# A change to a kernel

A Trainium2 kernel in Tile. Each change is traced through the code before it is run; then its result is given, and at the end why.

## The inputs

From the reference program:

~~~python
D_MODEL = 1024
BATCH = 1
SEQ = 2048
DEPTH = 1
MIX_WIDTH = D_MODEL
ATTN_WIDTH = MIX_WIDTH // 2
HEAD_DIM = 64
N_HEADS = ATTN_WIDTH // HEAD_DIM
SSM_WIDTH = MIX_WIDTH - ATTN_WIDTH
SSM_GROUP = 16
N_SSM_GROUPS = SSM_WIDTH // SSM_GROUP
STATE_DIM = 64
Q_BLOCK = 128
D_FF = ((8 * D_MODEL // 3 + 127) // 128) * 128
CONV_WIDTH = 3
IN_COLS = 3 * ATTN_WIDTH + N_HEADS + SSM_WIDTH
N_MOD = 6
EPS = 1e-6
NEG_INF = -1e30
kernel_name = "fox_s5_hymba_convffn_adaln"
_drawn_inputs = setup_inputs
def setup_inputs(seed: int = 0) -> dict:
    key = jax.random.key(seed)
    ks = jax.random.split(key, 26)
    f32 = jnp.float32
    nrm = lambda k, shp, s: jax.random.normal(k, shp, f32) * s
    L, D, G, P, C = DEPTH, D_MODEL, N_SSM_GROUPS, STATE_DIM, SSM_GROUP
    a_im_base = math.pi * jnp.arange(P, dtype=f32)
    return {
        "x": nrm(ks[0], (BATCH, SEQ, D), 1.0),
        "c": nrm(ks[1], (BATCH, D), 1.0),
        "w_ada": nrm(ks[2], (L, D, N_MOD * D), 0.5 * D ** -0.5),
        "b_ada": nrm(ks[3], (L, N_MOD * D), 0.02),
        "g_mix": 1.0 + nrm(ks[4], (L, D), 0.02),
        "w_in": nrm(ks[5], (L, D, IN_COLS), D ** -0.5),
        "b_fgate": 3.0 + nrm(ks[6], (L, N_HEADS), 0.5),
        "a_re": -0.5 + nrm(ks[7], (L, G, P), 0.01),
        "a_im": a_im_base + nrm(ks[8], (L, G, P), 0.01),
        "log_dt": jax.random.uniform(ks[9], (L, G), f32, math.log(1e-3), math.log(1e-1)),
        "ssm_b_re": nrm(ks[10], (L, G, P, C), (2 * C) ** -0.5),
        "ssm_b_im": nrm(ks[11], (L, G, P, C), (2 * C) ** -0.5),
        "ssm_c_re": nrm(ks[12], (L, G, C, P), (2 * P) ** -0.5),
        "ssm_c_im": nrm(ks[13], (L, G, C, P), (2 * P) ** -0.5),
        "d_skip": nrm(ks[14], (L, G, C), 1.0),
        "w_glu": nrm(ks[15], (L, G, C, C), C ** -0.5),
        "b_glu": nrm(ks[16], (L, G, C), 0.02),
        "g_attn_out": 1.0 + nrm(ks[17], (L, ATTN_WIDTH), 0.02),
        "g_ssm_out": 1.0 + nrm(ks[18], (L, SSM_WIDTH), 0.02),
        "w_out": nrm(ks[19], (L, MIX_WIDTH, D), MIX_WIDTH ** -0.5),
        "g_ffn": 1.0 + nrm(ks[20], (L, D), 0.02),
        "w_up": nrm(ks[21], (L, D, 2 * D_FF), D ** -0.5),
        "conv_w": nrm(ks[22], (L, CONV_WIDTH, D_FF), CONV_WIDTH ** -0.5),
        "conv_b": nrm(ks[23], (L, D_FF), 0.02),
        "w_down": nrm(ks[24], (L, D_FF, D), D_FF ** -0.5),
        "g_final": 1.0 + nrm(ks[25], (D,), 0.02),
    }
def setup_inputs(seed=0):
    import zlib
    import numpy as np
    out = dict(_drawn_inputs(seed))
    spreads = {}
    factors = {'g_mix': 8.0,
     'a_re': 64.0,
     'a_im': 27.464,
     'log_dt': 34.68,
     'ssm_b_re': 37.496,
     'ssm_b_im': 41.488,
     'ssm_c_re': 35.288,
     'ssm_c_im': 40.336,
     'b_glu': 8.0,
     'g_attn_out': 25.982,
     'g_ssm_out': 24.509,
     'g_ffn': 8.0,
     'conv_b': 23.362,
     'g_final': 7.878}
    for name, (base, spread) in spreads.items():
        noise = np.random.default_rng([zlib.crc32(name.encode()), seed]).standard_normal(out[name].shape)
        drawn = base * np.exp(spread * noise) if base else spread * noise
        out[name] = __import__('jax').numpy.asarray(drawn.astype(out[name].dtype))
    for name, factor in factors.items():
        out[name] = (out[name] * factor).astype(out[name].dtype)
    return out
~~~

## The kernel

This version passes the check below. Parts that the changes do not touch are left out, as marked.

~~~python
import itertools
import math
from contextlib import ExitStack, contextmanager
import numpy as np
import concourse.bass as bass
import concourse.tile as tile
from concourse import mybir
from concourse.masks import make_identity
from concourse._compat import with_exitstack
F32 = mybir.dt.float32
F32R = mybir.dt.float32r
BF16 = mybir.dt.bfloat16
# ... lines 13 to 16 left out
PSUM = bass.MemoryType.PSUM
DRAM = bass.MemoryType.DRAM
P = 128
S = 2048
D = 1024
KT = D // P
NB = 4
TB = S // NB
H = 8
NG = 32
NPAIR = NG // 2
DFF = 2816
# ... lines 29 to 35 left out
XB = 6
OPD = 0
RT = 1
# ... lines 39 to 56 left out
    for cc, (c0, n) in enumerate(((1024, 256), (1280, 256), (1536, 264), (1800, 256))):
# ... lines 58 to 60 left out
class Weights:
# ... lines 62 to 93 left out
    def get_kept(self, off, n):
# ... lines 95 to 104 left out
        self.nc.scalar.copy(hi[:, :n], raw[:, :n])
        return hi, lo
@with_exitstack
def hybrid_layer(ctx, tc, x, c_t, w_ada, b_col, gains, w_flat, bf_row, a_re, a_im, log_dt,
                 sb_re, sb_im, sc_re, sc_im, dskip, glu, bglu, conv, out):
    nc = tc.nc
    V, A, G, T, Q = nc.vector, nc.scalar, nc.gpsimd, nc.tensor, nc.sync
    const = ctx.enter_context(tc.tile_pool(name="const", bufs=1))
    wpool = ctx.enter_context(tc.tile_pool(name="w", bufs=2))
    small = ctx.enter_context(tc.tile_pool(name="small", bufs=4))
# ... lines 115 to 130 left out
    ones = const.tile([P, 1], F32, name="ones")
    G.memset(ones, 1.0)
# ... lines 133 to 146 left out
    bcol = const.tile([P, 48], F32, name="bcol")
    Q.dma_start(bcol, b_col)
    ct = const.tile([P, 8], F32, name="ct")
    Q.dma_start(ct, c_t)
    mod = {k: const.tile([P, 8], F32, name=f"mod_{k}") for k in ("gm", "sm", "tm", "gf", "sf", "tf")}
    ss_att = const.tile([P, 4 * NB], F32, name="ss_att")
    r_x = ct
# ... lines 154 to 164 left out
        V.tensor_scalar(out=i, in0=v.bitcast(I32), scalar1=1, scalar2=None, op0=ALU.logical_shift_right)
        V.tensor_scalar(out=i, in0=i, scalar1=-1.0, scalar2=RSQRT_MAGIC, op0=ALU.mult, op1=ALU.add)
# ... lines 167 to 175 left out
    sil = const.tile([P, 8], F32, name="sil")
    A.activation(sil, ct, AF.Tanh, scale=0.5)
    V.tensor_scalar(out=sil, in0=sil, scalar1=1.0, scalar2=0.5, op0=ALU.add, op1=ALU.mult)
    V.tensor_tensor(out=sil, in0=sil, in1=ct, op=ALU.mult)
    def dt(name, shape):
        return dram.tile(shape, F32, name=name)
    qb_d = [dt(f"qb{b}", [H, 2, 64, TB]) for b in range(NB)]
    kb_d = [dt(f"kb{b}", [H, 2, 64, TB]) for b in range(NB)]
    cum_d = dt("cum", [2, H, S])
    v_d = [dt(f"v{b}", [4, P, H, 2, 64]) for b in range(NB)]
    u_d = dt("u_d", [S, 512])
    att_d = [dt(f"att{b}", [4, P, TB]) for b in range(NB)]
    ssm_d = [dt(f"ssm{b}", [TB, 512]) for b in range(NB)]
# ... lines 189 to 194 stand in the diff
    vfu_slots, qk_slots, out_slots, up_slots, dn_slots = [], [], [], [], []
    for _, n, _, kn in _in_slots():
        vfu_slots.append((off, n * kn, n)); off += P * n * kn
    for _ in range(8):
        qk_slots.append((off, 1024)); off += P * 1024
    for _ in range(8):
        out_slots.append((off, 1024)); off += P * 1024
# ... lines 202 to 208 left out
    def opened(stack, name, **kw):
        return stack.enter_context(tc.tile_pool(name=name, reuse_waits="tile", **kw))
# ... lines 211 to 214 left out
    vq_psum = opened(vqp_ctx, "vq_ps", bufs=1, space=PSUM, side="right")
    in_ctx = ExitStack()
    qs_psum = in_ctx.enter_context(tc.tile_pool(name="qs_ps", bufs=1, space=PSUM))
    in_ps = in_ctx.enter_context(tc.tile_pool(name="in_ps", bufs=1, space=PSUM))
    xp = in_ctx.enter_context(tc.tile_pool(name="x", bufs=3))
    st = in_ctx.enter_context(tc.tile_pool(name="stage", bufs=2))
    def proj_ps():
        return in_ps.tile([P, 512], F32, name="proj_ps", tag="proj", bufs=4)
    def misc_ps():
        return in_ps.tile([P, 512], F32, name="misc_ps", tag="misc", bufs=1)
    def prep_ps():
        return in_ps.tile([P, 512], F32, name="prep_ps", tag="prep", bufs=1)
    def vq_ps():
        return vq_psum.tile([P, 512], F32, name="vq_ps", tag="vq", bufs=1)
    def pair_ps(pool):
        n = itertools.count()
        return lambda: vq_ps() if next(n) % 2 else pool.tile([P, 512], F32, name="qs_ps", tag="qs", bufs=1)
# ... lines 232 to 248 left out
    def ada_first(between):
        ps_fns = (vq_ps, lambda: qs_psum.tile([P, TB], F32, name="ada_ps", tag="qs", bufs=1))
        for hf in range(2):
            cols, js = slice(hf * TB, (hf + 1) * TB), slice(hf * 4, hf * 4 + 4)
            ps = ps_fns[hf]()
            for k in range(KT):
                nm = "h_lo" if hf == 0 else "h_hi"
                wt = hp.tile([P, TB], F32, name="wada", tag=nm, bufs=9)
                Q.dma_start(wt, w_ada[1, k, :, cols])
                T.matmul(ps[0:1, :], lhsT=sil[:, k : k + 1], rhs=wt, start=(k == 0), stop=(k == KT - 1))
            between(hf)
            row = ap_.tile([P, D], F32, name="ada_acc", tag="ada_acc", bufs=2)[:, 0:TB]
            A.copy(row[0:1, :], ps[0:1, :])
            pc = prep_ps()
            for j in range(4):
                T.matmul(pc[:, j : j + 1], lhsT=row[0:1, j * P : (j + 1) * P], rhs=ones[0:1, 0:1], start=True, stop=True)
            gm = mod["gm"][:, js]
            V.tensor_tensor(out=gm, in0=pc[:, 0:4], in1=bcol[:, 8 + hf * 4 : 12 + hf * 4], op=ALU.add)
            V.scalar_tensor_tensor(out=gm, in0=gm, scalar=1.0, in1=gain[:, js], op0=ALU.add, op1=ALU.mult)
    def ada_acc(sec, E):
        acc = ap_.tile([P, D], F32, name="ada_acc", tag="ada_acc", bufs=2)
        for k in range(KT):
            wt = xp.tile([P, D], F32, name="wada", tag="xt", bufs=XB)
            Q.dma_start(wt, w_ada[sec, k])
            if k == 0:
                E.tensor_scalar(out=acc, in0=wt, scalar1=sil[:, 0:1], scalar2=None, op0=ALU.mult)
            else:
                E.scalar_tensor_tensor(out=acc, in0=wt, scalar=sil[:, k : k + 1], in1=acc, op0=ALU.mult, op1=ALU.add)
        return acc
    def ada_col(acc, ps_fn, sec, dst, j0=0, n=8):
        ps = ps_fn()
        for j in range(n):
            T.matmul(ps[:, j : j + 1], lhsT=acc[:, j * P : (j + 1) * P], rhs=ones[:, 0:1], start=True, stop=True)
        c0 = sec * 8 + j0
        V.tensor_tensor(out=dst, in0=ps[:, 0:n], in1=bcol[:, c0 : c0 + n], op=ALU.add)
    def fold_gain(dst, g0):
        V.scalar_tensor_tensor(out=dst, in0=dst, scalar=1.0, in1=gain[:, g0 : g0 + 8], op0=ALU.add, op1=ALU.mult)
    sq_pool = [xp]
    def sum_squares(acc, first, src, cols, eng, tmp=None):
        if first:
            A.activation(acc[:, cols], src, AF.Square)
        else:
            sq = sq_pool[-1].tile([P, TB], F32, name="sq", tag="sq", bufs=2)[:, cols] if tmp is None else tmp
            A.activation(sq, src, AF.Square)
            eng.tensor_tensor(out=acc[:, cols], in0=acc[:, cols], in1=sq, op=ALU.add)
    def sq_acc():
        return sq_pool[-1].tile([P, TB], F32, name="sq_acc", tag="sq_acc", bufs=2)
    def token_sums(ps, acc, s0, n):
        for i in range(n):
            T.matmul(ps[:, i : i + 1], lhsT=acc[:, (s0 + i) * P : (s0 + i + 1) * P], rhs=ones[:, 0:1],
                     start=True, stop=True)
    def over_channels(ps, r, n):
        for i in range(n):
            T.transpose(ps[:, i * P : (i + 1) * P], r[:, i : i + 1].broadcast_to([P, P]), ident)
    def norm_sums(acc, ps_fn, late=False):
        ps = ps_fn()
        token_sums(ps, acc, 0, 4)
        return rsqrt_mean(ps[:, 0:4], 4, D, late)
    def norm_factor(acc, ps_fn, direct=False, late=False):
        return spread(norm_sums(acc, ps_fn, late), ps_fn, direct)
    def spread(r, ps_fn, direct=False):
        ps = ps_fn()
        over_channels(ps, r, 4)
        if direct:
            return ps
        rt = sq_pool[-1].tile([P, TB], F32, name="rt", tag="rt", bufs=RT)
        A.copy(rt, ps)
        return rt
    def h_parts():
        return [hp.tile([P, TB], F32R, name=f"h_{nm}", tag=f"h_{nm}", bufs=9) for nm in ("hi", "lo")]
    def split_h(f, shift=None, parts=None):
        hi, lo = parts or h_parts()
        if shift is None:
            A.copy(hi, f)
            V.tensor_tensor(out=lo, in0=f, in1=hi.bitcast(F32), op=ALU.subtract)
        else:
            A.activation(hi, f, AF.Identity, bias=shift)
            V.scalar_tensor_tensor(out=lo, in0=f, scalar=shift, in1=hi.bitcast(F32), op0=ALU.add, op1=ALU.subtract)
# ... lines 327 to 329 left out
    def modulate(rows, rt, scale, shift, keep=None):
        res = []
        for k in range(KT):
            f = h_f()
            V.scalar_tensor_tensor(out=f, in0=rows[k // 2][:, k % 2], scalar=scale[:, k : k + 1], in1=rt,
                                   op0=ALU.mult, op1=ALU.mult)
            if keep is not None:
                Q.dma_start(keep[k], f)
            res.append(split_h(f, shift[:, k : k + 1]))
        return res
    def load_x(b):
        rows, acc = [], sq_acc()
        for j in range(4):
            xt = xp.tile([P, 2, TB], F32, name="xt", tag="xt", bufs=XB)
            Q.dma_start(xt, x[b, j])
# ... lines 345 to 354 stand in the diff
        for k in range(KT):
            hi, lo = h_parts()
            f, sc = rows[k // 2][:, k % 2], mod["gm"][:, k : k + 1]
            A.activation(hi, f, AF.Copy, scale=sc)
            V.scalar_tensor_tensor(out=lo, in0=f, scalar=sc, in1=hi.bitcast(F32), op0=ALU.mult, op1=ALU.subtract)
            res.append((hi, lo))
        return res
    sm_hl = [st.tile([P, 8], F32R, name=f"sm_{nm}", bufs=1) for nm in ("hi", "lo")]
    bf2 = st.tile([P, H], F32, name="bf2", bufs=1)
    cmask = st.tile([P, 16], F32, name="cmask", bufs=1)
    V.reduce_max(out=cmask, in_=ident.rearrange("k (r c) -> k c r", r=8), axis=AX.X)
    def u_shifts(wu):
        A.copy(sm_hl[0], mod["sm"])
        V.tensor_tensor(out=sm_hl[1], in0=mod["sm"], in1=sm_hl[0].bitcast(F32), op=ALU.subtract)
        for cc in (2, 3):
# ... lines 370 to 372 left out
            for k in range(KT):
                wh, wl = (t[:, (k % 4) * n : (k % 4 + 1) * n] for t in sl[k // 4])
                lh, ll = (t[:, k : k + 1].broadcast_to([P, P]) for t in sm_hl)
                for j, (lt, rt) in enumerate(((lh, wh), (lh, wl), (ll, wh))):
                    T.matmul(ps[:, 0:n], lhsT=lt, rhs=rt, start=(k == 0 and j == 0), stop=(k == KT - 1 and j == 2))
            c0 = 8 if cc == 2 else 0
            if cc == 2:
                V.tensor_tensor(out=bf2, in0=ps[:, 0:8], in1=bf, op=ALU.add)
            t = st.tile([P, 256], F32, name="ust", tag="ust").rearrange("p (g c) -> p g c", c=16)
            V.tensor_tensor(out=t, in0=ps[:, c0 : c0 + 256].rearrange("p (g c) -> p g c", c=16),
                            in1=cmask.unsqueeze(1).broadcast_to([P, 16, 16]), op=ALU.mult)
# ... lines 384 to 392 left out
    def token_rows(pss, h, s0, sl, n):
        for k in range(KT):
            hi, lo = h[k]
            wh, wl = sl[k // 4]
            c0 = (k % 4) * n
            for i, ps in enumerate(pss):
                ts = slice((s0 + i) * P, (s0 + i + 1) * P)
                lh, ll = hi[:, ts], lo[:, ts]
                for j, (lt, rt) in enumerate(((lh, wh), (lh, wl), (ll, wh))):
# ... lines 402 to 408 stand in the diff
            pss = [proj_ps() for _ in range(4)] if (b, cc) in ((2, 2),) else [None] * 4
            if pss[0] is not None:
                token_rows(pss, h, 0, sl, n)
            for s, ps in enumerate(pss):
                if ps is None:
                    ps = proj_ps()
# ... lines 415 to 424 stand in the diff
                copy(ust, ps[:, c0 : c0 + 256])
                t0 = b * TB + s * P
                Q.dma_start(u_d[t0 : t0 + P, (cc - 2) * 256 : (cc - 1) * 256], ust)
        return h
    def proj_qkv(b, h, vq_ps, hook=None, each=iter(())):
        def qk(ms):
            ws = [weights.get(*qk_slots[m]) for m in ms]
            pss = [vq_ps() for _ in ms]
            for k in range(KT):
                hi, lo = h[k]
                for (wh, wl), ps in zip(ws, pss):
                    a, bb = wh[:, k * P : (k + 1) * P], wl[:, k * P : (k + 1) * P]
                    for i, (lt, rt) in enumerate(((a, hi), (a, lo), (bb, hi))):
                        mark[0] = T.matmul(ps, lhsT=lt, rhs=rt, start=(k == 0 and i == 0), stop=(k == KT - 1 and i == 2))
            for m, ps in zip(ms, pss):
# ... lines 440 to 442 left out
                A.activation(hi, ps, AF.Copy, scale=sc)
# ... lines 444 to 456 left out
        for cc in range(2):
            sl = [weights.get(*vfu_slots[cc * 2 + kh][:2]) for kh in range(2)]
            for s in range(4):
                ps = vq_ps()
# ... lines 461 to 463 left out
                A.copy(vst[:, :, 0, :], pv)
# ... lines 465 to 475 left out
        V.tensor_scalar(out=xx, in0=src, scalar1=88.0, scalar2=-170.0, op0=ALU.min, op1=ALU.max)
        V.tensor_scalar(out=n, in0=xx, scalar1=LOG2E, scalar2=MAGIC, op0=ALU.mult, op1=ALU.add)
        V.tensor_scalar(out=n, in0=n, scalar1=MAGIC, scalar2=None, op0=ALU.subtract)
        V.scalar_tensor_tensor(out=r, in0=n, scalar=-LN2_HI, in1=xx, op0=ALU.mult, op1=ALU.add)
        V.scalar_tensor_tensor(out=r, in0=n, scalar=-LN2_LO, in1=r, op0=ALU.mult, op1=ALU.add)
        cs = [1.0 / 5040, 1.0 / 720, 1.0 / 120, 1.0 / 24, 1.0 / 6, 0.5, 1.0]
        V.tensor_scalar(out=p, in0=r, scalar1=cs[0], scalar2=cs[1], op0=ALU.mult, op1=ALU.add)
# ... lines 483 to 485 left out
        V.tensor_tensor(out=p, in0=p, in1=r, op=ALU.mult)
        V.tensor_scalar(out=p, in0=p, scalar1=1.0, scalar2=None, op0=ALU.add)
        V.tensor_scalar(out=e, in0=n, scalar1=0.5, scalar2=MAGIC, op0=ALU.mult, op1=ALU.add)
        V.tensor_scalar(out=e, in0=e, scalar1=MAGIC, scalar2=None, op0=ALU.subtract)
        V.tensor_tensor(out=n, in0=n, in1=e, op=ALU.subtract)
# ... lines 491 to 496 left out
    bf = const.tile([P, H], F32, name="bf")
    Q.dma_start(bf, bf_row)
    f_all = st.tile([P, 16, H], F32, name="f_all", bufs=1)
    def forget():
        shp = [P, P]
        slots = [t[:, i * P : (i + 1) * P] for t in (xp.tile([P, D], F32, name="fg", tag="xt", bufs=XB) for _ in range(2))
                 for i in range(8)]
        def tl(nm, d=F32):
            return slots.pop().bitcast(d) if d != F32 else slots.pop()
        off_m = tl("off_m")
        G.memset(off_m, 1.0)
        ov = off_m.rearrange("p (h t) -> p h t", h=H)
        G.affine_select(out=ov, in_=ov, pattern=[[-16, H], [0, 16]], compare_op=ALU.is_ge, fill=0.0, base=0,
                        channel_multiplier=1)
# ... lines 511 to 519 stand in the diff
        V.reciprocal(out=q, in_=q)
        V.tensor_tensor(out=q, in0=q, in1=e, op=ALU.mult)
        V.tensor_tensor(out=s2, in0=q, in1=q, op=ALU.mult)
        V.tensor_scalar(out=y, in0=s2, scalar1=1.0 / 17, scalar2=1.0 / 15, op0=ALU.mult, op1=ALU.add)
        for m in (13, 11, 9, 7, 5, 3, 1):
            V.tensor_tensor(out=y, in0=y, in1=s2, op=ALU.mult)
            V.tensor_scalar(out=y, in0=y, scalar1=1.0 / m, scalar2=None, op0=ALU.add)
        V.scalar_tensor_tensor(out=y, in0=y, scalar=-2.0, in1=q, op0=ALU.mult, op1=ALU.mult)
        V.scalar_tensor_tensor(out=y, in0=z, scalar=0.0, in1=y, op0=ALU.min, op1=ALU.add)
        ps = misc_ps()
# ... lines 530 to 532 left out
        V.tensor_tensor_scan(out=cum, data0=ones.broadcast_to([P, P]), data1=lf, initial=0.0, op0=ALU.mult, op1=ALU.add)
        ps2 = misc_ps()
# ... lines 535 to 537 left out
        V.tensor_scalar(out=cum, in0=cum, scalar1=offs, scalar2=-1.0, op0=ALU.add, op1=ALU.mult)
        chi, clo = tl("hi", F32R), tl("lo", F32R)
        V.tensor_copy(chi, cum)
        V.tensor_tensor(out=clo, in0=cum, in1=chi.bitcast(F32), op=ALU.subtract)
# ... lines 542 to 547 left out
        V.tensor_scalar(out=n, in0=w, scalar1=2.0 / math.pi, scalar2=MAGIC, op0=ALU.mult, op1=ALU.add)
        V.tensor_scalar(out=n, in0=n, scalar1=MAGIC, scalar2=None, op0=ALU.subtract)
# ... lines 550 to 557 left out
        V.tensor_scalar(out=r, in0=r, scalar1=0.8, scalar2=-0.8, op0=ALU.min, op1=ALU.max)
        V.tensor_tensor(out=r2, in0=r, in1=r, op=ALU.mult)
        V.tensor_scalar(out=sp, in0=r2, scalar1=1.0 / 362880, scalar2=-1.0 / 5040, op0=ALU.mult, op1=ALU.add)
# ... lines 561 to 563 left out
        V.tensor_tensor(out=sp, in0=sp, in1=r, op=ALU.mult)
        V.tensor_scalar(out=cp, in0=r2, scalar1=-1.0 / 3628800, scalar2=1.0 / 40320, op0=ALU.mult, op1=ALU.add)
# ... lines 566 to 568 left out
        V.tensor_scalar(out=q, in0=n, scalar1=0.25, scalar2=MAGIC, op0=ALU.mult, op1=ALU.add)
        V.tensor_scalar(out=q, in0=q, scalar1=MAGIC, scalar2=-4.0, op0=ALU.subtract, op1=ALU.mult)
        V.tensor_tensor(out=q, in0=q, in1=n, op=ALU.add)
        V.tensor_scalar(out=q, in0=q, scalar1=2.0, scalar2=-2.0, op0=ALU.min, op1=ALU.max)
        V.scalar_tensor_tensor(out=t, in0=q, scalar=-1.0, in1=q, op0=ALU.mult, op1=ALU.max)
        V.tensor_scalar(out=n, in0=t, scalar1=-1.0, scalar2=2.0, op0=ALU.mult, op1=ALU.add)
        V.tensor_tensor(out=q, in0=q, in1=n, op=ALU.mult)
        V.tensor_scalar(out=t, in0=t, scalar1=-1.0, scalar2=1.0, op0=ALU.mult, op1=ALU.add)
        V.tensor_tensor(out=sn, in0=q, in1=cp, op=ALU.mult)
        V.tensor_tensor(out=n, in0=t, in1=sp, op=ALU.mult)
        V.tensor_tensor(out=sn, in0=sn, in1=n, op=ALU.add)
        V.tensor_tensor(out=cn, in0=t, in1=cp, op=ALU.mult)
        V.tensor_tensor(out=n, in0=q, in1=sp, op=ALU.mult)
        V.tensor_tensor(out=cn, in0=cn, in1=n, op=ALU.subtract)
# ... lines 583 to 590 left out
    def ssm_tables(pp):
        misc_ps = prep_ps
# ... lines 593 to 609 left out
        V.tensor_tensor(out=zr, in0=ar, in1=dtt, op=ALU.mult)
        V.tensor_tensor(out=zi, in0=ai, in1=dtt, op=ALU.mult)
# ... lines 612 to 618 left out
        V.tensor_tensor(out=lr[:, 1, :], in0=e1, in1=wc, op=ALU.mult)
        V.tensor_tensor(out=li[:, 1, :], in0=e1, in1=ws, op=ALU.mult)
        for m in (1, 2, 4):
            fr = lr[:, m : m + 1, :].broadcast_to([P, m, NPAIR])
            fi = li[:, m : m + 1, :].broadcast_to([P, m, NPAIR])
            cmul(V, lr[:, m + 1 : 2 * m + 1, :], li[:, m + 1 : 2 * m + 1, :], lr[:, 1 : m + 1, :], li[:, 1 : m + 1, :],
                 fr, fi, t8[:, 0:m, :])
        V.tensor_tensor(out=r8, in0=e1, in1=e1, op=ALU.mult)
        V.tensor_tensor(out=r8, in0=r8, in1=r8, op=ALU.mult)
        V.tensor_tensor(out=r8, in0=r8, in1=r8, op=ALU.mult)
        nr, den, fr, fi = tl("nr"), tl("den"), tl("fr"), tl("fi")
        V.tensor_scalar(out=nr, in0=lr[:, 1, :], scalar1=1.0, scalar2=None, op0=ALU.subtract)
        ni = li[:, 1, :]
        V.tensor_tensor(out=den, in0=ar, in1=ar, op=ALU.mult)
        V.tensor_tensor(out=t4, in0=ai, in1=ai, op=ALU.mult)
        V.tensor_tensor(out=den, in0=den, in1=t4, op=ALU.add)
        V.reciprocal(out=den, in_=den)
        V.tensor_tensor(out=fr, in0=nr, in1=ar, op=ALU.mult)
        V.tensor_tensor(out=t4, in0=ni, in1=ai, op=ALU.mult)
        V.tensor_tensor(out=fr, in0=fr, in1=t4, op=ALU.add)
        V.tensor_tensor(out=fr, in0=fr, in1=den, op=ALU.mult)
        V.tensor_tensor(out=fi, in0=ni, in1=ar, op=ALU.mult)
        V.tensor_tensor(out=t4, in0=nr, in1=ai, op=ALU.mult)
        V.tensor_tensor(out=fi, in0=fi, in1=t4, op=ALU.subtract)
        V.tensor_tensor(out=fi, in0=fi, in1=den, op=ALU.mult)
# ... lines 644 to 663 left out
        for j in range(8):
            A.copy(lrr[:, j, :], lr[:, 7 - j, :])
            A.copy(lir[:, j, :], li[:, 7 - j, :])
# ... lines 667 to 669 left out
        for i0, tr_, ti_ in ((3, pl_re, pl_im), (7, ph_re, ph_im)):
            G.memset(tr_[:, :, 0:1], 1.0)
            G.memset(ti_[:, :, 0:1], 0.0)
            for i in range(4):
                m = 1 << i
                shp = [P, NPAIR, m]
                cmul(V, tr_[:, :, m : 2 * m], ti_[:, :, m : 2 * m], tr_[:, :, 0:m], ti_[:, :, 0:m],
                     wr[i + i0].unsqueeze(2).broadcast_to(shp), wi[i + i0].unsqueeze(2).broadcast_to(shp), pt8[:, :, 0:m])
        def batches(marks):
# ... lines 679 to 681 left out
            for q in range(4):
                with tc.issue_after(marks[q].ins):
                    qs = slice(4 * q, 4 * q + 4)
                    td = tab_d[q].rearrange("q p n -> p q n")
                    def powers(t, n):
                        return t.rearrange("p m q -> p q m")[:, qs, :].unsqueeze(3).broadcast_to([P, 4, n, 16])
                    def coef(t, n):
                        return t[:, qs, :].unsqueeze(2).broadcast_to([P, 4, n, 16])
                    rt = tl("rt", [P, 2, 16, 16])
# ... lines 691 to 694 left out
                    cmul(V, e_re, e_im, coef(bbr, 8), coef(bbi, 8), powers(lrr, 8), powers(lir, 8),
                         rt.rearrange("p q a b -> p (q a b)").rearrange("p (q m c) -> p q m c", q=4, m=8))
                    for r0 in range(0, 4, 2):
# ... lines 698 to 700 left out
                        hr_, hi_, lr_, li_ = (t[:, ps_, :].unsqueeze(d).broadcast_to(shp)
                                              for t, d in ((ph_re, 3), (ph_im, 3), (pl_re, 2), (pl_im, 2)))
                        cmul(V, c_t_, s_t_, hr_, hi_, lr_, li_, rt)
                        G.dma_start(td[:, r0 : r0 + 2, 256:512], c_t_.rearrange("p q a b -> p q (a b)"))
                        G.dma_start(td[:, r0 : r0 + 2, 512:768], s_t_.rearrange("p q a b -> p q (a b)"))
                    for half in range(2):
                        ps = misc_ps()
# ... lines 708 to 715 left out
                        V.tensor_tensor(out=dg, in0=ident[0:16, 0:16].unsqueeze(1).broadcast_to([16, 4, 16]),
                                        in1=dsq.unsqueeze(2).broadcast_to([16, 4, 16]), op=ALU.mult)
# ... lines 718 to 721 left out
                    for pr in range(4):
                        wb = tl("wb", [P, 2 * P])
                        ps = misc_ps()
                        for a, e in enumerate((e_re, e_im)):
                            T.transpose(ps[:, a * P : (a + 1) * P], e[:, pr].rearrange("p j c -> p (j c)"), ident)
                        A.copy(wb, ps[:, 0 : 2 * P])
                        Q.dma_start(td[:, pr, 0:256], wb)
                    for a, f in enumerate((f_re, f_im)):
                        c0 = 768 + a * P
                        Q.dma_start(td[:, :, c0 : c0 + P], f[:, :, 1:9, :].rearrange("p q m c -> p q (m c)"))
        return batches
    def ssm(sp, sps):
        hb = sp.tile([P, NG], F32, name="hb", bufs=1)
        Q.dma_start(hb, bglu)
        V.tensor_scalar(out=hb, in0=hb, scalar1=0.5, scalar2=None, op0=ALU.mult)
# ... lines 737 to 739 left out
        def stage_a(p, vin):
# ... lines 741 to 752 left out
            csb = cs.unsqueeze(1).broadcast_to([P, 2, 256])
            snb = sn.unsqueeze(1).broadcast_to([P, 2, 256])
            ps = sps.tile([P, 512], F32, name="in_ps", tag="in", bufs=1)
            c0 = (p % 4) * 32
            for kb in range(2):
                uc = sp.tile([P, 2, 8, 16], F32, name="uc", tag="uc")
                A.copy(uc, vin[kb][:, :, c0 : c0 + 32].rearrange("k j (g c) -> k g j c", g=2))
                for g in range(2):
# ... lines 761 to 769 stand in the diff
                for g in range(2):
                    T.matmul(ss[g * 64 : (g + 1) * 64, a * 256 : (a + 1) * 256], lhsT=wb[:, a, g * 64 : (g + 1) * 64],
                             rhs=ug[:, g, :], start=True, stop=True)
            sv = ss.rearrange("p (a k) -> p a k", a=2)
            m1 = sp.tile([P, 2, 256], F32, name="m1", tag="m1")
            m2 = sp.tile([P, 2, 256], F32, name="m2", tag="m2")
            V.tensor_tensor(out=m1, in0=sv, in1=csb, op=ALU.mult)
# ... lines 777 to 780 left out
            for a in range(2):
                V.tensor_tensor_scan(out=gg[:, a], data0=r8[:, p : p + 1].broadcast_to([P, 256]), data1=m1[:, a],
# ... lines 783 to 789 left out
            return ft, ttg, glt, ug, hs
        def stage_b(p, vout, ft, ttg, glt, ug, hs):
            yp = sps.tile([P, 512], F32, name="y_ps", tag="y", bufs=1)
            for g in range(2):
                yo = yp[:, g * 256 : (g + 1) * 256]
                T.matmul(yo, lhsT=ttg[:, g, :], rhs=ug[:, g, :], start=True, stop=False)
# ... lines 796 to 798 left out
            A.activation(y2, yp, AF.Square, scale=math.sqrt(0.044715))
            V.scalar_tensor_tensor(out=y2, in0=y2, scalar=1.0, in1=yp, op0=ALU.add, op1=ALU.mult)
            A.activation(y2, y2, AF.Tanh, scale=math.sqrt(2.0 / math.pi))
# ... lines 802 to 808 left out
            for g in range(2):
                A.activation(th[:, g * 256 : (g + 1) * 256], gp[:, g * 256 : (g + 1) * 256], AF.Tanh, scale=0.25,
# ... lines 811 to 813 left out
            c0 = (p % 4) * 32
# ... lines 815 to 819 left out
            for kb in range(2):
                A.activation(vout[kb][:, :, c0 : c0 + 32].rearrange("k t (g c) -> k g t c", g=2),
                             pt[:, kb * 256 : (kb + 1) * 256].rearrange("k (g t c) -> k g t c", g=2, t=8), AF.Copy, scale=0.25)
        vin = vout = None
        pend = None
        for p in range(NPAIR + 1):
# ... lines 826 to 835 left out
            if pend is not None:
# ... lines 837 to 840 left out
                if pp_ % 4 == 3:
                    cols = slice((pp_ // 4) * P, (pp_ // 4 + 1) * P)
                    for kb in range(2):
                        for hf in range(2):
                            dst = ssm_d[kb * 2 + hf][:, cols].rearrange("(k j) c -> k j c", j=8)
                            Q.dma_start(dst, vout[kb][hf * 64 : (hf + 1) * 64])
            pend = nxt
    def att_max(b, h):
# ... lines 849 to 861 left out
        def part(ch, s):
# ... lines 863 to 867 left out
            to = mx[:, s, ch : ch + 1]
            if ch == b:
                sc = ps[:, 0 : (s + 1) * P]
                V.tensor_tensor_reduce(out=sc, in0=sc, in1=mask_q[:, (3 - s) * P :], scale=1.0, scalar=3.0 * NEG,
                                       op0=ALU.add, op1=ALU.max, accum_out=to)
            else:
                V.reduce_max(out=to, in_=ps[:, 0:n], axis=AX.X)
# ... lines 875 to 898 left out
    def att_main(b, h, qa, qb, ka):
        o_ps = att_ps.tile([P, 512], F32, name="o_ps", tag="o", bufs=1)
        acc = [att_pool.tile([P, TB], F32, name=f"acc{j}", tag=f"acc{j}", bufs=1) for j in range(2 if b else 1)]
        state = {"first": True, "held": None, "kb": None, "vt": None, "acc": [False, False]}
        def part(ch, i):
# ... lines 904 to 911 left out
            c0 = min(i * P, 256) if ch == b else 0
# ... lines 913 to 925 left out
            if e0 > c0:
                G.memset(pf[:, c0:e0], 0.0)
            A.activation(pf[:, e0:], ps[:, e0:], AF.Exp)
            A.copy(ph[:, cs], pf[:, cs])
# ... lines 930 to 933 left out
            if not state["acc"][j]:
                eng.tensor_copy(acc[j], pf)
                state["acc"][j] = True
            else:
                eng.tensor_tensor(out=acc[j][:, cs], in0=acc[j][:, cs], in1=pf[:, cs], op=ALU.add)
# ... lines 939 to 945 left out
        def fin():
# ... lines 947 to 955 left out
            A.copy(at[mine], o_ps[other])
            V.tensor_tensor(out=at[mine], in0=o_ps[mine], in1=at[mine], op=ALU.add)
            if b > 0:
                V.tensor_tensor(out=acc[0], in0=acc[0], in1=acc[1], op=ALU.add)
            A.copy(sums[mine], acc[0][other])
            V.tensor_tensor(out=sums[mine], in0=sums[mine], in1=acc[0][mine], op=ALU.add)
# ... lines 962 to 969 left out
            A.copy(rx.rearrange("p (a n) -> p a n", n=64), rd.unsqueeze(2).broadcast_to([P, 8, 64]))
# ... lines 971 to 979 left out
            if h == H - 1:
# ... lines 981 to 989 left out
    def attention(blocks, lead=0):
        heads = [(b, h) for b in blocks for h in range(H)]
# ... lines 992 to 1005 left out
    def ada_late(sec, key):
        late_acc.append((ada_acc(sec, V), sec, key))
    def ada_cols():
        with tc.issue_after(mark[0].ins):
            while late_acc:
                acc, sec, key = late_acc.pop(0)
                ada_col(acc, prep_ps, sec, mod[key])
    def ada_mid(pool, sec, key):
        for hf in range(2):
            acc = pool.tile([P, TB], F32, name="ada_mid", tag="ka2", bufs=1)
            for k in range(KT):
                wt = att_pool.tile([P, TB], F32, name="wada", tag=f"ka{3 + k % 2}", bufs=1)
                Q.dma_start(wt, w_ada[sec, k, :, hf * TB : (hf + 1) * TB])
                sc = sil[:, k : k + 1]
                if k == 0:
                    V.tensor_scalar(out=acc, in0=wt, scalar1=sc, scalar2=None, op0=ALU.mult)
                else:
                    V.scalar_tensor_tensor(out=acc, in0=wt, scalar=sc, in1=acc, op0=ALU.mult, op1=ALU.add)
                if k == KT - 1:
                    ada_col(acc, max_ps, sec, mod[key][:, hf * 4 : hf * 4 + 4], hf * 4, 4)
                yield
    ap_ = in_ctx.enter_context(tc.tile_pool(name="ada", bufs=1))
    with tc.tile_pool(name="prep", bufs=1) as pp, tc.tile_pool(name="wu", bufs=1) as wup:
        wu = []
        def between(hf):
            if hf == 0:
                wu.extend(load_u_weights(wup, vfu_slots[4:5]))
                wu.append(load_x(2))
            else:
                wu.extend(load_u_weights(wup, vfu_slots[5:6]))
        ada_first(between)
        rows0 = wu.pop(1)
        batches = ssm_tables(pp)
        wu += load_u_weights(wup, vfu_slots[6:8])
        marks = []
        for b in (2, 3, 1):
            if b == 1:
                ada_cols()
            h = proj_u(b, rows0 if b == 2 else load_x(b), wu)
            marks.append(mark[0])
            if b == 2:
                ada_late(0, "sm")
        u_shifts(wu)
        batches(marks + marks[-1:])
        rows0 = load_x(0)
        proj_qkv(1, h, pair_ps(qs_psum))
        ada_late(4, "gf")
        h = proj_u(0, rows0, wu)
        ada_late(3, "sf")
        forget()
        ada_cols()
        fold_gain(mod["gf"], 8)
        ada_late(2, "tm")
    proj_qkv(0, h, pair_ps(qs_psum), ada_cols)
# ... lines 1060 to 1071 left out
    qs_ps = pair_ps(qs_last_ps)
    def qs_last():
        return qs_last_ps.tile([P, 512], F32, name="qs_ps", tag="qs", bufs=1)
# ... lines 1075 to 1079 left out
    def row(tag="row"):
        return row_pool[tag].tile([P, 2, TB], F32, name="row", tag="row", bufs=4)
# ... lines 1082 to 1085 left out
    def mix_t(b, tag="row", late_parts=None, ps_fn=None):
# ... lines 1087 to 1095 left out
        rows, ss = [], small.tile([P, 8], F32, name="ss")
        for s in range(4):
            t = row(tag)
# ... lines 1099 to 1102 left out
            rows.append(t)
        res = {}
        rs = rsqrt_mean(ss[:, 0:4], 4, 512)
        for s in range(4):
            f = rows[s][:, 1]
            V.tensor_scalar(out=f, in0=f, scalar1=rs[:, s : s + 1], scalar2=None, op0=ALU.mult)
        for k in range(4):
            ps = ps_fn()
            for s in range(4):
                T.transpose(ps[:, s * P : (s + 1) * P], rows[s][:, 1, k * P : (k + 1) * P], ident)
            f = scratch()
            A.activation(f, ps, AF.Copy, scale=gain[:, 20 + k : 21 + k])
            res[4 + k] = split_h(f, parts=parts(4 + k))
        ra = spread(rsqrt_mean(ss_att[:, 4 * b : 4 * b + 4], 4, 512), ps_fn)
        for k in range(4):
            f = rows[k][:, 0]
# ... lines 1119 to 1121 left out
    def out_proj(b, mt, tag="row", hooks={}):
        xs, acc = [], sq_acc()
        for j in range(4):
            t = row(tag)
            Q.dma_start(t, x[b, j])
            xs.append(t)
        for d in range(8):
# ... lines 1129 to 1131 left out
            for k in (4, 5, 6, 7, 0, 1, 2, 3):
                hi, lo = mt[k]
                a, bb = wh[:, k * P : (k + 1) * P], wl[:, k * P : (k + 1) * P]
                for lt, rt in ((a, hi), (a, lo), (bb, hi)):
                    mark[0] = T.matmul(ps, lhsT=lt, rhs=rt, start=(i == 0), stop=(i == 23))
                    i += 1
            f = xs[d // 2][:, d % 2]
            V.scalar_tensor_tensor(out=f, in0=ps, scalar=mod["tm"][:, d : d + 1], in1=f, op0=ALU.mult, op1=ALU.add)
            if b in x1_d:
                Q.dma_start(x1_d[b][d], f)
            sum_squares(acc, d == 0, f, slice(0, TB), V)
# ... lines 1143 to 1145 left out
        return xs, acc
    def h2_of(b, xs, acc):
        ps_fn = ff_ps if b == 0 else op_ps
        return modulate(xs, norm_factor(acc, ps_fn, True, b == 0), mod["gf"], mod["sf"])
    def up(h2, i):
        pss = []
        for br in range(2):
# ... lines 1153 to 1155 left out
            for k in range(KT):
                hi, lo = h2[k]
                a, bb = wh[:, k * P : (k + 1) * P], wl[:, k * P : (k + 1) * P]
                for lt, rt in ((a, hi), (a, lo), (bb, hi)):
                    filler(ps, lt, rt, n, 23)
# ... lines 1161 to 1168 left out
        V.scalar_tensor_tensor(out=t, in0=gs[:, 1 : TB + 1], scalar=cv[:, i, 1:2], in1=t, op0=ALU.mult, op1=ALU.add)
        V.scalar_tensor_tensor(out=t, in0=gs[:, 2 : TB + 2], scalar=cv[:, i, 2:3], in1=t, op0=ALU.mult, op1=ALU.add)
        A.activation(gs[:, 0:TB], t, AF.Tanh, scale=0.5)
        V.scalar_tensor_tensor(out=t, in0=gs[:, 0:TB], scalar=1.0, in1=t, op0=ALU.add, op1=ALU.mult)
        V.scalar_tensor_tensor(out=t, in0=t, scalar=0.5, in1=pss[1], op0=ALU.mult, op1=ALU.mult)
# ... lines 1174 to 1198 left out
    def finish(b, sq):
        rt = norm_factor(sq, op_ps, late=b == 1)
# ... lines 1201 to 1213 left out
    def up_rows(f1, one):
# ... lines 1215 to 1219 left out
        f2, t1 = [], []
# ... lines 1221 to 1236 left out
    def up_pair(i, ops, ups):
# ... lines 1238 to 1325 left out
        t1 = comb(b12, b11, c13[:, 0])
# ... lines 1327 to 1332 left out
    def down_both(ap, rp, dps, misc):
# ... lines 1334 to 1337 left out
        def w_cols(f0, n, d):
            raw = wpool.tile([P, WSLOT], F32, name="w_raw", tag="w_raw", bufs=2)
            o, c0 = 0, 0
# ... lines 1341 to 1493 left out
        for b in (2, 3):
# ... lines 1495 to 1510 left out
            else:
# ... lines 1512 to 1528 left out
                rows = ap.tile([P, 6 * P], F32, name="rows", tag="s12", bufs=2)
                with tc.high_priority():
                    for p in range(2):
                        finish_last(3, y[3], r[p], p, rows, misc, bank)
    def norm_of(b, yt, sq, misc):
        ps = misc()
        token_sums(ps, sq, 0, 4)
        r = rsqrt_mean(ps[:, 0:4], 4, D, True)
        rt = spread(r, misc, True)
        rb = []
        def norm(ds):
            if not rb:
                rb.append(sq_pool[-1].tile([P, TB], F32, name="rt", tag="rt", bufs=RT))
                A.copy(rb[0], rt)
            for d in ds:
                if d in (1, 3, 5):
                    A.activation(yt[d], yt[d], AF.Copy, scale=gain[:, 24 + d : 25 + d])
                    G.tensor_tensor(out=yt[d], in0=yt[d], in1=rb[0], op=ALU.mult)
                else:
                    V.scalar_tensor_tensor(out=yt[d], in0=yt[d], scalar=gain[:, 24 + d : 25 + d], in1=rt,
# ... lines 1549 to 1552 left out
    def last_factor(yt, sq, p, ps_fn):
# ... lines 1554 to 1557 left out
        for t in (sq, end):
            for i in range(2):
                c = (2 * p + i) * P
                T.matmul(ps[:, i : i + 1], lhsT=t[:, c : c + P], rhs=ones[:, 0:1], start=(t is sq and i == 0),
                         stop=(t is end), skip_group_check=True)
        return rsqrt_mean(ps[:, 0:2], 2, D, True)
    def finish_last(b, yt, r, p, rows, ps_fn, bank):
        ts = slice(p * 256, (p + 1) * 256)
        rt = ra = ps_fn()[:, 0:256]
        over_channels(rt, r, 2)
# ... lines 1568 to 1570 left out
        rb = rows[:, ts]
        rb_copy = A.copy(rb, ra)
        for d in (1, 0, 3, 2, 5, 4, 7, 6):
            o = yt[d][:, ts]
            if d in (0, 2, 4):
                A.activation(o, o, AF.Copy, scale=gain[:, 24 + d : 25 + d])
                G.tensor_tensor(out=o, in0=o, in1=rb, op=ALU.mult)
            else:
                with ExitStack() as late:
                    if d > 5:
                        late.enter_context(tc.issue_after(root_of[0][0].ins))
                    V.scalar_tensor_tensor(out=o, in0=o, scalar=gain[:, 24 + d : 25 + d], in1=rt,
# ... lines 1583 to 1585 left out
    with tc.tile_pool(name="ssm", bufs=2) as sp, tc.tile_pool(name="ssm_ps", bufs=1, space=PSUM) as sps:
# ... lines 1587 to 1592 left out
    fps = opened(ff_ctx, "ffn_ps", bufs=2, space=PSUM)
    row_pool = {"row": opened(rp_ctx, "rows", bufs=4)}
    fp = opened(fp_ctx, "ffn", bufs=2)
    actp = opened(act_ctx, "act", bufs=6)
    sq_pool.append(fp)
    with tc.high_priority():
        mt = mix_t(0)
# ... lines 1600 to 1610 stand in the diff
    sc_extra += [qs_last, vq_ps]
    with tc.high_priority():
        x1, sq1 = out_proj(0, mt)
        yt += [y_tile(d, F32) for d in range(8)]
        h2 = h2_of(0, x1, sq1)
    attention((1, 2, 3), LEAD)
    att_ctx.close()
# ... lines 1618 to 1625 left out
    def block2(step):
        if step == 0:
            ops["r2"] = norm_sums(ops["sq2"], op_ps, True)
        else:
            one = h_rows(ops["x2"], spread(ops["r2"], op_ps, True))
            ops["f1"] = [one(k) for k in range(8)]
    def block3():
        steps = up_rows(ops["f1"], h_rows(xb, spread(ops["r3"], op_ps, True)))
        rows = next(steps)
        for nm in ("b11", "b21"):
            ops[nm] = [split_h(f) for f in rows[nm]]
        next(steps)
        ops["t1"] = [split_h(f, parts=late_pair(late, 14)) for f in rows["t1"]]
        next(steps)
        spare = [f("hh", [P, TB + 2 * (f is vq_a)], F32R)[:, 0:TB] for f in (vq_b, vq_c, vq_a) for _ in range(2)]
        ops["t2"] = [split_h(f, parts=late_pair(late, 14) if k < 3 else spare[0:2]) for k, f in enumerate(rows["t2"])]
        next(steps)
        ops["b22"] = [split_h(rows["b22"][k], parts=spare[2 + 2 * k : 4 + 2 * k] if k < 2 else None) for k in range(3)]
        return steps, rows
    for b in range(2):
        i = 0
        for g, n in enumerate(FFG):
# ... lines 1648 to 1657 left out
            for d in range(8):
# ... lines 1659 to 1667 left out
                if last and d == OPD:
                    with behind():
                        r = norm_sums(sq1 if b == 0 else sqb, op_ps, b == 1)
                if last and d == OPD + 1:
                    with behind():
                        if b == 0:
                            h2 = modulate(x1n, spread(r, op_ps, True), mod["gf"], mod["sf"])
                        else:
                            ops["r3"] = r
                            steps, rows = block3()
# ... lines 1678 to 1686 left out
    with tc.high_priority():
        ops["b22"].append(split_h(rows["b22"][3], parts=late_pair(up, 6)))
# ... lines 1689 to 1691 left out
        ops["t3"] = [split_h(f, parts=new()) for f, new in zip(rows["t3"], free)]
        next(steps)
        ops["t4"] = [split_h(f, parts=[part(fp, 1, f"yt{2 * k + j}") for j in range(2)]) for k, f in enumerate(rows["t4"])]
# ... lines 1695 to 1708 left out
    with ExitStack() as stk:
# ... lines 1710 to 1713 left out
        def misc():
            return dps.tile([P, 512], F32, name="misc_ps", tag="misc", bufs=2)
        down_both(ap, rp, dps, misc)
    hp_ctx.close()
def _layout(inp):
# ... lines 1719 to 1737 left out
    for i in range(NFF):
        for br in range(2):
            c0 = br * DFF + i * P
# ... lines 1741 to 1785 left out
~~~

## The check

Each version is built for the chip and then run in the instruction-level simulator with its race detector on. The run must end, and the outputs must be finite and agree with the reference within bounds. A version can fail by a data race, a semaphore race, a deadlock, NaN or inf, wrong values, a read of memory that it has not written, or a refusal by the build. The simulator fills memory that was never written with NaN and refuses most reads of bytes that still belong to an earlier tile. Tile gives a tile its slot at its first write; tiles of one tag take their slots in the order in which the code first writes them, while other ready work may be reordered; a deadlock over slots is found when the kernel is built.

## Change 1, to the kernel above

~~~diff
--- before.py
+++ after.py
@@ -189,6 +189,7 @@
     tab_d = [dt(f"tab{q}", [4, P, 1024]) for q in range(4)]
     tt_d = [dt(f"tt{q}", [8, P, P]) for q in range(4)]
     x1_d = {b: [dt(f"x1_{b}_{d}", [P, TB]) for d in range(8)] for b in (2, 3)}
+    f_d = dt("f3", [KT, P, TB])
     act_d = {i: dt(f"act{i}", [2, P, 2, TB]) for i in FIRST + LAST}
     op_d = {j: {k: dt(f"op{j}{k}", [P, 2, TB]) for k in KINDS} for js in JOINT for j in js}
     off = 0
@@ -345,10 +346,9 @@
             rows.append(xt)
             for a in range(2):
                 sum_squares(acc, j == 0 and a == 0, xt[:, a], slice(0, TB), V)
-        if b < 2:
+        if b != 2:
             return rows, norm_factor(acc, misc_ps)
-        r = norm_sums(acc, misc_ps)
-        V.tensor_copy(r_x[:, (b - 2) * 4 : (b - 1) * 4], r)
+        V.tensor_copy(r_x[:, 0:4], norm_sums(acc, misc_ps))
         return rows, None
     def scaled(rows):
         res = []
@@ -402,7 +402,7 @@
                     mark[0] = T.matmul(ps[:, 0:n], lhsT=lt, rhs=rt[:, c0 : c0 + n], start=(k == 0 and j == 0),
                              stop=(k == KT - 1 and j == 2))
     def proj_u(b, rows, wu):
-        h = modulate(*rows, mod["gm"], mod["sm"]) if b < 2 else scaled(rows[0])
+        h = modulate(*rows, mod["gm"], mod["sm"], f_d if b == 3 else None) if b != 2 else scaled(rows[0])
         for cc in (2, 3):
             n = vfu_slots[cc * 2][2]
             sl = wu[(cc - 2) * 2 : (cc - 2) * 2 + 2]
@@ -415,10 +415,10 @@
                     token_rows([ps], h, s, sl, n)
                 c0 = 8 if cc == 2 else 0
                 def copy(o, i):
-                    if b < 2:
+                    if b != 2:
                         A.copy(o, i)
                     else:
-                        A.activation(o, i, AF.Copy, scale=r_x[:, (b - 2) * 4 + s : (b - 2) * 4 + s + 1])
+                        A.activation(o, i, AF.Copy, scale=r_x[:, s : s + 1])
                 if cc == 2:
                     copy(f_all[:, b * 4 + s, :], ps[:, 0:8])
                 ust = st.tile([P, 256], F32, name="ust", tag="ust")
@@ -511,9 +511,9 @@
         G.affine_select(out=off_m, in_=off_m, pattern=[[1, P]], compare_op=ALU.is_ge, fill=0.0, base=-1,
                         channel_multiplier=-1)
         z, az, q, s2, y = tl("z"), tl("az"), tl("q"), tl("s2"), tl("y")
-        for t0, shift in ((0, bf), (8, bf2)):
-            V.tensor_tensor(out=z.rearrange("p (h t) -> p t h", h=H)[:, t0 : t0 + 8], in0=f_all[:, t0 : t0 + 8],
-                            in1=shift.unsqueeze(1).broadcast_to([P, 8, H]), op=ALU.add)
+        for t0, t1, shift in ((0, 8, bf), (8, 12, bf2), (12, 16, bf)):
+            V.tensor_tensor(out=z.rearrange("p (h t) -> p t h", h=H)[:, t0:t1], in0=f_all[:, t0:t1],
+                            in1=shift.unsqueeze(1).broadcast_to([P, t1 - t0, H]), op=ALU.add)
         V.scalar_tensor_tensor(out=az, in0=z, scalar=-1.0, in1=z, op0=ALU.mult, op1=ALU.min)
         e = exp_acc(None, az, shp, "fx", tl)
         V.tensor_scalar(out=q, in0=e, scalar1=2.0, scalar2=None, op0=ALU.add)
@@ -761,9 +761,9 @@
                     T.transpose(ps[:, g * 256 + kb * P : g * 256 + (kb + 1) * P],
                                 uc[:, g].rearrange("k j c -> k (j c)"), ident)
             ug = sp.tile([P, 2, 256], F32, name="ug", tag="ug")
-            A.copy(ug[:, :, 0:P], ps.rearrange("p (g k) -> p g k", g=2)[:, :, 0:P])
+            A.copy(ug.rearrange("p g k -> p (g k)"), ps)
             for g in range(2):
-                A.activation(ug[:, g, P:], ps[:, g * 256 + P : (g + 1) * 256], AF.Identity,
+                A.activation(ug[:, g, P : P + 64], ug[:, g, P : P + 64], AF.Identity,
                              bias=u_shift[:, 2 * p + g : 2 * p + g + 1])
             ss = sps.tile([P, 512], F32, name="ss_ps", tag="in", bufs=1)
             for a in range(2):
@@ -1600,11 +1600,12 @@
     mid = itertools.chain(*(ada_mid(att_pool, sec, key) for sec, key in ((5, 'tf'),)))
     for b in (2, 3):
         h = []
-        rt = spread(r_x[:, (b - 2) * 4 : (b - 1) * 4], qs_ps, True)
+        rt = spread(r_x[:, 0:4], qs_ps, True) if b == 2 else None
         for k in range(KT):
             f = h_f()
-            Q.dma_start(f, x[b, k // 2][:, k % 2])
-            V.scalar_tensor_tensor(out=f, in0=f, scalar=mod["gm"][:, k : k + 1], in1=rt, op0=ALU.mult, op1=ALU.mult)
+            Q.dma_start(f, x[b, k // 2][:, k % 2] if b == 2 else f_d[k])
+            if b == 2:
+                V.scalar_tensor_tensor(out=f, in0=f, scalar=mod["gm"][:, k : k + 1], in1=rt, op0=ALU.mult, op1=ALU.mult)
             h.append(split_h(f, mod["sm"][:, k : k + 1]))
         proj_qkv(b, h, qs_ps, each=mid)
     ka_t.append(itertools.cycle(ka_all + aug_tiles(att_pool, "ka", 3, 2) + aug_tiles(fp, "kx", 1)))
~~~

### Trace

1. The diff, hunk by hunk.
   - Hunk 1 adds a DRAM tile `f_d`, [8, 128, 512] F32.
   - Hunk 2 (`load_x`): block 3 now returns `norm_factor(acc, misc_ps)` (misc bank, tag "rt" bufs 1). Only block 2 stores its factor, in `r_x[:, 0:4]`.
   - Hunk 3 (`proj_u`): block 3 now calls `modulate(*rows, mod["gm"], mod["sm"], f_d)`. Only block 2 keeps `scaled`.
   - Hunk 4: the copy out of PSUM is scaled only for block 2.
   - Hunk 5 (`forget`): three ranges of `f_all`, with `bf2` for 8..12 only.
   - Hunk 6 (`stage_a`): the whole of `ug` is copied, then the bias goes to columns 128..191 only.
   - Hunk 7 (second pass): block 3 reads `f_d[k]` without the multiply.

2. Hunk 1 and the DRAM round trip. `modulate` runs `Q.dma_start(keep[k], f)` for k = 0..7. `keep[k]` is [128, 512] and f is the [P, TB] product x·gm·rt, without the shift. Hunk 7 reads `f_d[k]` with the same shape and then `split_h(f, mod["sm"][:, k : k + 1])`, which adds the shift once. `f_d` is a Tile DRAM tile like `u_d`, so the read depends on the write. The write DMA and `split_h` both only read f. For k = 0, 3 and 7 the slice written is the slice read. Closed.

3. Hunk 2, factors. `r_x = ct`, [P, 8]. For block 2, columns 0..3 are written after `sil` has read `ct` in `A.activation(sil, ct, ...)` and `in1=ct`. The old block 3 used columns 4..7, and no printed reader of those remains: hunk 4 reads `r_x[:, s : s + 1]`, s = 0..3, for b = 2, and hunk 7 reads `r_x[:, 0:4]` for b = 2. Closed.

4. Tag "rt", one slot. The calls that take it in this phase are `load_x(3)`, `load_x(1)` and `load_x(0)`. Block 3's rt is last read by the eighth `scalar_tensor_tensor` of `modulate`, inside `proj_u(3)`. That call is traced before `load_x(1)`, so the second rt tile waits only on earlier readers. Tag "misc" has one bank: `norm_sums` is done with its bank when `rsqrt_mean` has read it, and `spread` then takes the next. No cycle follows from these lines.

5. Tag "xt", six slots. Block 2's four rows are followed by the eight `wada` tiles of `ada_late(0, "sm")`, then block 3's four rows. Each `wada` tile has one V reader that comes before the later rows in code order. No cycle here either.

6. Hunk 3, operands of `modulate` for b = 3. Question: who writes `mod["gm"]` and `mod["sm"]` before that call? `ada_first(between)` writes `gm` in both halves: columns 0..3 at hf = 0 and 4..7 at hf = 1. It is traced before the loop, so `gm` is ready. `mod["sm"]` needs its own search.

7. Writers of `mod["sm"]`. It is made by `const.tile([P, 8], F32, name=f"mod_{k}")`, with no memset beside it. `ada_late(0, "sm")` does only `late_acc.append((ada_acc(sec, V), sec, key))`: it builds the accumulator `acc` and leaves the column tile alone. The write is `V.tensor_tensor(out=dst, ...)` in `ada_col(acc, prep_ps, sec, mod[key])`, and that is reached only from `ada_cols()`.

8. The loop by hand, `for b in (2, 3, 1)`:
   - b = 2: `ada_cols()` is not called. `proj_u(2, rows0, wu)` uses `scaled`, which reads only `mod["gm"]`. Then `ada_late(0, "sm")` queues the accumulator in `late_acc`.
   - b = 3: `if b == 1` is false, so `ada_cols()` is not called. `proj_u(3, load_x(3), wu)` enters `modulate` with `shift = mod["sm"]`. At k = 0 it does `split_h(f, shift[:, 0:1])`, that is `A.activation(hi, f, AF.Identity, bias=shift)` and `V.scalar_tensor_tensor(out=lo, in0=f, scalar=shift, ...)`. The same follows for k = 3 and k = 7.
   - b = 1: `ada_cols()` runs now and gives `mod["sm"]` its first write, then `proj_u(1)`.
   In the old code b = 3 took `scaled`, so the shift was first read at b = 1, just after `ada_cols()`. The diff leaves this loop unaltered.

9. Could something reorder the write ahead of the read? Tile records dependencies in the order of the code, so a write traced after a read is a later write and has to follow it. It also sits under `tc.issue_after(mark[0].ins)`, where `mark[0]` is by then the last matmul of `proj_u(3)`, and that matmul consumes the h tiles made from the shift. The write therefore comes after the read on every schedule. Could a left-out line write `sm` earlier? The bodies of `proj_u`, `load_x`, `modulate` and the loop are printed around the call, and the one printed path that passes key "sm" to a writer is the b = 1 call. The read of all eight columns of `mod_sm` meets bytes that nothing has written.

10. Hunk 4. For b = 3, `A.copy(o, i)` takes PSUM to SBUF unscaled, which fits a fully normalised h. `f_all[:, 12 + s]` then lacks only the gate bias. Legal for ScalarE.

11. Hunk 5. The ranges 0..8, 8..12 and 12..16 cover 16 columns once, and the broadcast shapes [P, 8, H], [P, 4, H], [P, 4, H] match. Block 2 gets `bf2`, which `u_shifts` writes before `forget`. Closed.

12. Hunk 6. Column kb·128 + k stands for eight tokens, so block 2's tokens 1024..1535 are columns 128..191, which is P : P + 64. Columns 192..255, block 3, now carry the shift from `modulate`. The activation works in place with equal in and out patterns on the ScalarE queue, and Tile tracks the overlap with the copy. `ug` [P, 2, 256] flattened is 512 wide, as is `ps`. Closed.

13. Hunk 7. `rt` is None for b = 3 and the multiply that would use it is under `if b == 2`. `mod["sm"]` has been written long before this pass. Closed.

14. Weighing. Geometry, DRAM reuse, the split of gate shifts and the slot order all hold. The one fault is the early read of `mod["sm"]` in `modulate` for block 3: the first write comes from the `ada_cols()` of trip b = 1, one trip too late, on every schedule. The tile has no written bytes at that read, and a NaN result would only be its consequence. The forecast is a refusal over a read of memory never written, met at or before block 3's first `split_h`.

Verdict before the run: it reads memory that it has not written, or goes out of bounds (chance of passing: 3 in 100).

### Result

The version read memory that it had not written, or went out of bounds.

~~~text
RuntimeError: Attempt to read data for sbuf tensor mod_sm_98 (id: 17) accessed memory that's uninitialized
~~~

## Trying a fix

Steps 7 and 8 found this: `mod_sm_98` (id: 17) is the tile `mod["sm"]`, read by `modulate` for block 3 before the first `ada_cols()`. That call must move to trip b = 3, where `ada_late(0, "sm")` has already queued the accumulator.

~~~diff
--- before.py
+++ after.py
@@ -1040,5 +1040,5 @@
         marks = []
         for b in (2, 3, 1):
-            if b == 1:
+            if b == 3:
                 ada_cols()
             h = proj_u(b, rows0 if b == 2 else load_x(b), wu)
~~~

The accumulator is queued at the end of trip b = 2, so `ada_cols()` at trip 3 writes all eight columns before `proj_u(3)` reads them. Its `prep` bank and `issue_after` on block 2's last matmul add no cycle visible in the printed lines. At b = 1 the list would be empty, so nothing is lost. The remaining risk is slot order in left-out lines such as `h_f`, or a value fault that the first stop hid. Chance of passing: 88 in 100.

The patched version passed the check.

The run confirms that flushing the queue one trip earlier cures the fault; the patched version was not run on a chip. The move puts the column write before block 3's `modulate`, which reads it as its shift. By `issue_after` the column matmuls now follow block 2's last matmul instead of block 3's. Calling `ada_cols()` directly after `ada_late(0, "sm")` is another place. That left-out lines such as `h_f` hid no deadlock is settled for this build.

## Why change 1 failed

The deciding rule is in the check: a version can fail by a read of memory that it has not written, and this read of the shift was refused. The order comes from the code. Before the change, block 3 took `scaled`, which does not read the shift, so its first reader was block 1, behind the conditional flush.

A chip would be harmed too: by the code, block 3's h in `proj_u(3)` would take whatever bytes the tile held as its shift, and the SSM inputs and forget-gate columns derived from it would be wrong. Block 3's queries, keys and values come from the second pass, which reads `f_d` without a shift and adds `mod["sm"]` after its write. Not run on a chip.

The trace in hindsight. The forecast before the first run was right. Steps 7 to 9 decided it. Step 5 counts "the eight `wada` tiles of `ada_late(0, "sm")`", which holds, as KT = 1024 / 128 = 8. Step 12's columns hold: tokens 1024..1535 over 8 are 128..191. Step 13 holds where it says that `mod["sm"]` "has been written long before this pass": the flush precedes the second pass in the failing version and in the patched version.

Step 3 rested partly on left-out lines, since it spoke of printed readers only. The failing result settles the doubt of step 9 over a hidden earlier write. The slot doubts of steps 4 and 5 are settled for the build of the failing version, which ended without a deadlock, and the patched version passed with the flush before block 3's rows.

To carry over. When a change sends a loop trip down a path that reads a further operand, find the first write of the bytes it reads and check that it is traced before that read, above all where the write is deferred through a queue such as `late_acc` and flushed under a condition on the loop index.
